# A change to a kernel

A Trainium2 kernel in raw Bass. Each change is traced through the code before it is run; then its result is given, and at the end why.

## The inputs

From the reference program:

~~~python
D_MODEL = 1024
BATCH = 1
SEQ = 1024
DEPTH = 2
DEC_BATCH = 8
DEC_SEQ = 8
PAST_LEN = 512
PAGE_SIZE = 128
N_META = 16
BLOCK = 128
N_EVEN = (DEPTH + 1) // 2
N_ODD = DEPTH // 2
H_A = 8
DH_A = 64
W_A = H_A * DH_A
SB_BIAS_LO = 5.0
SB_BIAS_HI = 9.0
H_B = 8
DH_B = 64
W_B = H_B * DH_B
R_DECAY = 64
R_ICLR = 64
R_GATE = 128
B_COLS = 3 * W_B + R_DECAY + R_ICLR + R_GATE
AB_COLS = 3 * W_A + B_COLS
H_C = 4
DK_C = 128
DV_C = 256
QK_C = H_C * DK_C
V_C = H_C * DV_C
CONV_W = 4
C_COLS = 2 * QK_C + V_C + 2 * H_C + V_C
D_FF = math.ceil(8 * D_MODEL / 3 / 256) * 256
RMS_EPS = 1e-6
GN_EPS = 64e-5
kernel_name = 'sb_rwkv7_mlstm_hybrid_step'
~~~

The reference program's inputs, by name, type and shape:

~~~text
x_prompt: float32 [1, 1024, 1024]
x_sample: float32 [8, 8, 1024]
cache_k: float32 [1, 40, 128, 8, 64]
cache_v: float32 [1, 40, 128, 8, 64]
page_table: int32 [8, 4]
state_wkv: float32 [1, 8, 8, 64, 64]
state_shift: float32 [1, 8, 1792]
state_mlstm_c: float32 [1, 8, 4, 128, 256]
state_mlstm_n: float32 [1, 8, 4, 128]
state_mlstm_m: float32 [1, 8, 4]
state_conv: float32 [1, 8, 3, 1024]
meta_tokens: float32 [16, 1024]
g_mix_pre: float32 [2, 1024]
g_mix_post: float32 [2, 1024]
g_ffn_pre: float32 [2, 1024]
g_ffn_post: float32 [2, 1024]
w_in_ab: float32 [1, 1024, 3328]
w_out_ab: float32 [1, 1024, 1024]
sb_bias: float32 [1, 8]
rwkv_mu: float32 [1, 1792]
rwkv_w0: float32 [1, 512]
rwkv_w_decay_up: float32 [1, 64, 512]
rwkv_a0: float32 [1, 512]
rwkv_w_iclr_up: float32 [1, 64, 512]
rwkv_w_gate_up: float32 [1, 128, 512]
rwkv_k_k: float32 [1, 512]
rwkv_k_a: float32 [1, 512]
rwkv_r_k: float32 [1, 512]
rwkv_ln_w: float32 [1, 512]
rwkv_ln_b: float32 [1, 512]
w_in_c: float32 [1, 1024, 3080]
conv_w: float32 [1, 4, 1024]
conv_b: float32 [1, 1024]
mlstm_b_i: float32 [1, 4]
mlstm_b_f: float32 [1, 4]
mlstm_norm_w: float32 [1, 1024]
w_out_c: float32 [1, 1024, 1024]
w_ffn_gate: float32 [2, 1024, 2816]
w_ffn_up: float32 [2, 1024, 2816]
w_ffn_down: float32 [2, 2816, 1024]
~~~

## The kernel

This version passes the check below. Parts that the changes do not touch are left out, as marked.

~~~python
# ... lines 1 to 4 stand in the diff
ALU = mybir.AluOpType
ACT = mybir.ActivationFunctionType
F32 = mybir.dt.float32
F32R = mybir.dt.float32r
I32 = mybir.dt.int32
ds = bass.ds
P = 128
D_MODEL = 1024
KT = D_MODEL // P
N_META, SEQ = 16, 1024
TP = N_META + SEQ
NSEQ, LSEQ = 8, 8
TS = NSEQ * LSEQ
T = TP + TS
NCH = 3
CW = T // NCH
NH, DH = 8, 64
NPAIR = NH // 2
# ... lines 23 to 34 left out
class Stage:
# ... lines 36 to 59 left out
    def pool_dma_sem(self, name):
        return self.nc.alloc_semaphore(name=f"{self.name}_{name}")
# ... lines 62 to 76 left out
def part_waits(engine, parted):
    engine.sem_inc(parted, 1)
# ... lines 79 to 161 left out
class Operand:
# ... lines 163 to 186 left out
    def parts_on_act(self, act):
        plain = self.gain is None
        if not plain:
            act.wait_ge(self.eps_set, 1)
            for ch in range(NCH):
                act.wait_ge(self.summed, ch + 1)
                act.activation(self.rstd[:, chunk(ch)], self.banks(ch), ACT.Ln, bias=self.eps[:, 0:1],
# ... lines 194 to 233 left out
class Sums:
# ... lines 235 to 247 left out
    def on_act(self, act):
        act.wait_ge(self.eps_set, 1)
        for ch in range(NCH):
            at = self.rstd[:, chunk(ch)]
            if self.by is None:
                act.wait_ge(self.summed, ch + 1)
                act.activation(at, self.banks(ch), ACT.Ln, bias=self.eps[:, 0:1], scale=1.0 / D_MODEL
# ... lines 255 to 257 left out
            else:
                act.wait_ge(self.weighed, 2 * ch + 2)
                t = self.by[:, ch, :]
                act.activation(t, t, ACT.Ln, bias=self.eps[:, 0:1], scale=1.0 / D_MODEL).then_inc(self.log_done, 1)
# ... lines 262 to 275 left out
class Added:
# ... lines 277 to 287 left out
    def on_act(self, act, between):
# ... lines 289 to 291 left out
        def root(ch):
            at = self.rstd[:, chunk(ch)]
            act.wait_ge(self.summed, ch + 1)
            act.activation(at, self.bank, ACT.Ln, bias=self.eps[:, 0:1], scale=1.0 / D_MODEL).then_inc(self.log_done, 1)
# ... lines 296 to 347 left out
def project_added(nc, name, c, x, w, n_tiles, store, edge, width):
    n = n_tiles // 2
    ends = slice(TP - LSEQ, T)
    with Stage(nc, name) as s:
# ... lines 352 to 358 left out
        stored = [s.pool_dma_sem(f"stored{p}") for p in range(2)]
# ... lines 360 to 458 left out
def project_heads(nc, name, c, hi, lo, w, mix, rstd, move=None):
    n = KT // 2
    with Stage(nc, name) as s:
# ... lines 462 to 486 left out
        def _(act):
# ... lines 488 to 493 left out
            def copy_out(u):
# ... lines 495 to 497 left out
                for ch in range(NCH):
                    act.wait_ge(unit_done[p], i * 3 + (ch + 1))
                    act.activation(mix[:, u, chunk(ch)], ps[:, p, ch, 0:CW], ACT.Copy).then_inc(copied[p], 1)
# ... lines 501 to 505 left out
            for k in range(KT):
                act.activation(hi[:, k, :], mix[:, k, :], ACT.Copy).then_inc(x_hi_done, 1)
# ... lines 508 to 516 left out
        def _(dve):
# ... lines 518 to 530 left out
            for k in range(KT):
                dve.wait_ge(x_hi_done, k + 1)
                dve.tensor_tensor(lo[:, k, :], mix[:, k, :], hi[:, k, :].bitcast(F32), ALU.subtract
# ... lines 534 to 881 left out
def project_and_prepare(nc, c, a, o, x, xT, x_dram, qk_out, prep, edge, shift_in, carry, mix):
# ... lines 883 to 912 left out
    with Stage(nc, "ab") as s:
# ... lines 914 to 926 left out
        log_w, iclr, gate, cum = (mix[:, k, :] for k in range(4))
# ... lines 928 to 936 left out
        k_stored, stored = s.pool_dma_sem("k_stored"), s.pool_dma_sem("stored")
# ... lines 938 to 975 left out
        def _(pool):
# ... lines 977 to 983 left out
            def tokens(kv, src, i):
# ... lines 985 to 991 left out
            for i in range(NPAIR):
                pool.wait_ge(act_done, ACTS("gate2", i))
                store(prepared(5, 1, i), mix[:, 2:3, :])
# ... lines 995 to 1001 left out
                tokens("k", k_tok, i)
# ... lines 1003 to 1005 left out
                tokens("v", v_tok, i)
# ... lines 1007 to 1085 left out
        def _(act):
# ... lines 1087 to 1105 left out
            def tokens(i, name, dst):
# ... lines 1107 to 1130 left out
            with act.Fori(0, NPAIR) as i:
# ... lines 1132 to 1134 left out
                for ch in range(NCH):
                    copy_out(nth(i, 0), 0, ch)
                    evict(i, f"decay{ch}", log_w, ACT.Sigmoid, bias=par[:, W0, :])
# ... lines 1138 to 1140 left out
                for ch in range(NCH):
                    copy_out(nth(i, 1), 1, ch)
                    evict(i, f"iclr{ch}", iclr, ACT.Sigmoid, bias=par[:, A0, :])
# ... lines 1144 to 1167 left out
                for ch in range(NCH):
                    copy_out(nth(i, 4), 0, ch)
                    tokens(i, f"kT{ch}", k_tok)
# ... lines 1171 to 1173 left out
                for ch in range(NCH):
                    copy_out(nth(i, 5), 1, ch)
                    tokens(i, f"vT{ch}", v_tok)
        @block.vector
        def _(dve):
# ... lines 1179 to 1215 left out
            with dve.Fori(0, NPAIR) as i:
                g2 = mix[:, ds(i + NPAIR, 1), :]
# ... lines 1218 to 1260 left out
                                              op0=ALU.mult, op1=ALU.mult))
                dve.wait_ge(dve_done, DVE("kk_unit", i))
                step(dve.scalar_tensor_tensor(out=be_ka[:, 0, :], in0=al_ro[:, 0, :], scalar=-1.0, in1=iclr,
                                              op0=ALU.mult, op1=ALU.mult))
                dve.wait_ge(dve_done, DVE("be_base", i))
                step(dve.tensor_tensor(al_ro[:, 0, :], al_ro[:, 0, :], log_w, ALU.mult))
                step(dve.tensor_tensor(be_ka[:, 0, :], be_ka[:, 0, :], cum, ALU.mult))
                mine = carry[:, ds(i, 1), :]
                e_of = small_e[:, :].unsqueeze(1)
                step(dve.tensor_tensor(mine[:, :, 0:7], e_of[:, :, E_AT:E_AT + 7], e_of[:, :, M_AT + 1:M_AT + 8], ALU.mult))
                step(dve.tensor_tensor(mine[:, :, 7:8], e_of[:, :, EM_AT:EM_AT + 1], e_of[:, :, M_AT:M_AT + 1], ALU.mult))
                step(dve.tensor_copy(mine[:, :, 8:17], e_of[:, :, E_AT + 7:E_AT + 16]))
                split(nth(i, 6), 0)
                for ch in range(NCH):
                    dve.wait_ge(pe_done, PE(f"bonus{ch}", i))
                    step(dve.tensor_tensor(g2[:, :, chunk(ch)], extra[:, 1:2, in_bank], raw[:, 2:3, chunk(ch)], ALU.mult))
# ... lines 1277 to 1283 stand in the diff
        q_diag = s.sb("q_diag", [P, NPAIR, NSEQ, 2, LSEQ])
        WIN = 2 * NH * LSEQ
        q_pad, w_pad = s.sb("q_pad", [P, NPAIR, NSEQ * WIN + 16]), s.sb("w_pad", [P, NSEQ, NPAIR * P + 16])
        q_flat = q_pad[:, :, :].rearrange("p k n -> p (k n)")
        w_flat = w_pad[:, :, :].rearrange("p b n -> p (b n)")
        v_sb = s.sb("v_new", [TS, NH * DH])
        bias8, bias_row = s.sb("bias8", [P, NH]), s.sb("bias_row", [P, NSEQ, NH, LSEQ])
        table = s.sb("table", [1, NSEQ * N_PAGES], I32)
        k_page, v_page = s.sb("k_page", [P, 2, NSEQ, NH * DH]), s.sb("v_page", [P, 2, NSEQ, NH * DH])
        kT = s.sb("kT", [P, 2, NPAIR, P])
        z, e = s.sb("z", [P, W]), s.sb("e", [P, W])
        soft, later, w = s.sb("soft", [P, W]), s.sb("later", [P, W]), s.sb("w", [P, W])
        z_ps = s.ctx.enter_context(nc.psum_tensor("atts_z_ps", [P, 2, W], F32))
        sum_ps = s.ctx.enter_context(nc.psum_tensor("atts_sum_ps", [P, W], F32))
        out_ps = s.ctx.enter_context(nc.psum_tensor("atts_out_ps", [P, NPAIR, NSEQ, 2, LSEQ], F32))
        t_ps = s.ctx.enter_context(nc.psum_tensor("atts_t_ps", [P, 2, NPAIR, P], F32))
# ... lines 1300 to 1305 stand in the diff
            s.sem(n) for n in ("z_mm", "z_scaled", "z_capped", "exp_done", "log_done", "sp_max"))
        sums_mm, later_done, w_done, att_done, pv_mm = (s.sem(n) for n in
                                                        ("sums_mm", "later_done", "w_done", "att_done", "pv_mm"))
        sp_masked, att_masked, out_done, parted = (s.sem(n) for n in ("sp_masked", "att_masked", "out_done", "parted"))
        block = s.block()
        seq_mask = c["same_seq_earlier"][:, :].rearrange("k (b t) -> k b t", t=LSEQ)
        @block.sync
        def _(sp):
            sp.dma_start(table[:, :], page_table.rearrange("(o b) n -> o (b n)", o=1)).then_inc(table_in, 16)
            for x, row in ((q, 0), (k_new, NPAIR)):
                sp.dma_start(x[:, :, :], proj[row * P:(row + NPAIR) * P, TP:].rearrange("(k p) t -> p k t", p=P)
                             ).then_inc(inputs, 16)
            sp.dma_start(v_sb[:, :], v_new).then_inc(inputs, 16)
            sp.dma_start(bias8[:, :], bias[0:1, :].to_broadcast([P, NH])).then_inc(inputs, 16)
            sp.wait_ge(table_in, 16)
            def page(j, b):
                return ds(sp.value_load(table[0:1, ds((b + 1) * N_PAGES - 1 - j, 1)], min_val=0,
                                        max_val=cache_k.shape[0] - 1), 1)
            with sp.Fori(0, N_PAGES // 2) as i:
                for slot in range(2):
                    sp.wait_ge(kT_done, i * (2 * NSEQ) + (slot + 1) * NSEQ)
                    part_waits(sp, parted)
                    for b in range(NSEQ):
                        sp.dma_start(k_page[:, slot, b, :],
                                     cache_k[page(i * 2 + slot, b)].rearrange("o t h d -> (o t) (h d)")
                                     ).then_inc(k_in[slot][b], 16)
                    sp.wait_ge(pv_mm, i * 2 + (slot + 1))
                    part_waits(sp, parted)
                    for b in range(NSEQ):
                        sp.dma_start(v_page[:, slot, b, :],
                                     cache_v[page(i * 2 + slot, b)].rearrange("o t h d -> (o t) (h d)")
                                     ).then_inc(v_in[slot][b], 16)
        @block.gpsimd
        def _(pool):
            pool.memset(q_diag[:, :, :, :, :], 0.0).then_inc(q_zero, 1)
# ... lines 1341 to 1346 stand in the diff
                pe.wait_ge(sp_max, n + 1)
                if not later_too:
                    pe.wait_ge(sp_masked, NH)
                if later_too:
                    pe.wait_ge(w_done, n)
                mm = pe.matmul(sum_ps[0:keys, :], c["neg_tri"][0:keys, 0:keys], soft[0:keys, :], start=True,
                               stop=not later_too)
                if later_too:
                    pe.wait_ge(later_done, n)
                    mm = pe.matmul(sum_ps[0:keys, :], c["neg_ones"][:, 0:keys], later[:, :], start=False, stop=True)
                mm.then_inc(sums_mm, 1)
            pe.sem_inc(pv_mm, 1)
            pe.wait_ge(inputs, 64)
            pe.wait_ge(q_set, 2)
            for hp in range(NPAIR):
                mm = pe.matmul(z_ps[0:TS, 1, :].rearrange("k (b c) -> k b c", b=NSEQ)[:, :, hp * 16:hp * 16 + 16],
                               k_new[:, hp, :], q_diag[:, hp, :, :, :].rearrange("p b h t -> p b (h t)"),
# ... lines 1364 to 1409 left out
        def _(dve):
# ... lines 1411 to 1436 left out
            dve.wait_ge(pads_zero, 1)
# ... lines 1438 to 1459 left out
            for hh in range(2):
                rows = slice(64 * hh, 64 * hh + 64)
                dve.tensor_copy(mix[rows, 0:NPAIR, TP:].rearrange("p k (b t) -> p k b t", t=LSEQ),
                                out_ps[rows, :, :, hh, :]).then_inc(out_done, 1)
        @block.scalar
        def _(act):
            load_exp_ln(nc, act)
            act.sem_inc(kT_done, 2 * NSEQ)
            def weights(n, keys):
                act.wait_ge(z_capped, n + 1)
                act.activation(e[0:keys, :], e[0:keys, :], ACT.Exp).then_inc(exp_done, 1)
                act.wait_ge(exp_done, n + 1)
                act.activation(e[0:keys, :], e[0:keys, :], ACT.Ln, bias=1.0).then_inc(log_done, 1)
                act.wait_ge(w_done, n + 1)
                if keys < P:
                    act.activation(w[0:keys, :], w[0:keys, :], ACT.Exp).then_inc(att_done, 1)
                else:
                    act.activation(w_pad[:, :, 0:NPAIR * P].rearrange("k b (p n) -> k b p n", n=P)[:, :, :, 0:16],
                                   w[:, :].rearrange("k (b p n) -> k b p n", b=NSEQ, n=16), ACT.Exp).then_inc(att_done, 1)
            def copies(i):
                for b in range(NSEQ):
                    act.wait_ge(turned, i * NSEQ + (b + 1))
# ... lines 1482 to 1487 stand in the diff
BLOCK = 16
LEVELS = (4, 5, 6)
def level_masks(pool, levels, made):
    for k, l in enumerate(LEVELS):
        size = 2 << l
        half = size // 2
        m = levels[:, k, :].rearrange("t (b s) -> t b s", s=size)
        pool.memset(m, 1.0).then_inc(made, 1)
        pool.wait_ge(made, 4 * k + 1)
        pool.affine_select(out=m, in_=m, compare_op=ALU.is_ge, fill=0.0, base=0,
                           pattern=[[-size, P // size], [0, size]], channel_multiplier=1).then_inc(made, 1)
        pool.wait_ge(made, 4 * k + 2)
        pool.affine_select(out=m, in_=m, compare_op=ALU.is_ge, fill=0.0, base=half - 1,
                           pattern=[[size, P // size], [0, size]], channel_multiplier=-1).then_inc(made, 1)
        pool.wait_ge(made, 4 * k + 3)
        pool.memset(m[:, :, 0:half], 0.0).then_inc(made, 1)
def dense(dram):
    return dram[:, 0:P * P].rearrange("q (t s) -> t q s", s=P)
def diagonal(dram):
# ... lines 1507 to 1513 stand in the diff
    if part == 0:
        engine.memset(blocks[:, 0:BLOCK * BLOCK:BLOCK + 1], 1.0).then_inc(done, 1)
    for k in BLOCK_PARTS[part]:
        rows = BLOCK - 1 - k
        of = scratch[:, 0:rows * k].rearrange("z (i j) -> z i j", j=k)
        engine.wait_ge(done, n + 2 * k - 1)
        engine.tensor_tensor(of, z[:, k + 1:BLOCK, k:k + 1].to_broadcast([BLOCKS, rows, k]),
                             z[:, k:k + 1, 0:k].to_broadcast([BLOCKS, rows, k]), ALU.mult).then_inc(done, 1)
        engine.wait_ge(done, n + 2 * k)
        engine.tensor_tensor(z[:, k + 1:BLOCK, 0:k], z[:, k + 1:BLOCK, 0:k], of, ALU.add).then_inc(done, 1)
    if part == len(BLOCK_PARTS) - 1:
        engine.wait_ge(done, n + BLOCK_OPS - 1)
        engine.tensor_copy(turned.rearrange("z (i j) -> z i j", j=BLOCK), z.rearrange("z i j -> z j i")).then_inc(done, 1)
BLOCKS = 4 * P // BLOCK
def weave(plan, *streams):
    for which in plan:
        next(streams[which])
def attention_and_rwkv(nc, c, a, o, qk_in, v_tokens, bias, prep, carry, mix, strict_d, t_d, u_d):
# ... lines 1532 to 1535 left out
    levels_of = [(), LEVELS, LEVELS, LEVELS, LEVELS] * NPAIR
    problems = [[(N, hh) for N in tiles for hh in range(2)] for tiles in groups]
    group_of = {N: g for g, tiles in enumerate(groups) for N in tiles}
    tile_order = [N for tiles in groups for N in tiles]
    previous = dict(zip(tile_order[1:], tile_order))
    rows_of = [r for _, r in TILES] * NPAIR
    col_of = [slice(at, at + r) for at, r in TILES] * NPAIR
    def halves(g):
        return len(problems[g]) // 2
    def pair_of(N):
        return N // NT
    def is_sample(N):
        return N % NT == SAMPLE
    def alike(g):
        tiles = groups[g]
        if rows_of[tiles[0]] == rows_of[tiles[-1]]:
            return [(0, 2 * len(tiles), tiles[0])]
        return [(2 * k, 2 * k + 2, N) for k, N in enumerate(tiles)]
    def part_of(g, h):
# ... lines 1555 to 1568 stand in the diff
        for k in range(max(len(inverse), len(tiles))):
            for items in inverse[k:k + 1] + tiles[k:k + 1] + blocks[k:k + 1]:
                r_steps += items
    r_steps = [("st_in", 0, 0), ("st_in", 0, 1)] + r_steps
    SPACING = 3
    def spread(at, items):
        for item in items:
            r_steps.insert(at, item)
            at = min(at + SPACING, len(r_steps))
    for i in range(NPAIR):
        r_steps.insert(r_steps.index(("x", NT * i + SAMPLE)) - SPACING, ("seq", NT * i + SAMPLE))
        sample_out = [("states_out", i, k) for k in range(2)] + [("state_saved", i)]
        if i + 1 < NPAIR:
            sample_out += [("st_in", i + 1, k) for k in range(2)]
        spread(r_steps.index(("s", NT * i + SAMPLE)) + SPACING, sample_out)
        post = [("mean", i, ch) for ch in range(NCH)] + [("sq", i)] + [("var", i, ch) for ch in range(NCH)]
        at = r_steps.index(("s", NT * i + LAST)) + 1
        spread(at, post[:1] + [("state_out", i)] + post[1:] + [("rstd", i), ("fin", i)])
    G = 512
    steps = []
    blocks = [(N_META + G, 8), (N_META, 4)]
    for i in range(NPAIR):
        for hh in range(2):
            for q0, top in blocks:
                for kt in range(top, -1, -1):
                    lo = max(0, N_META + P * (kt - 1) - q0) if kt else 0
                    steps.append((i, hh, q0, G, kt, lo, kt > 0 and N_META + P * (kt - 1) >= q0, kt == 0))
            steps.append((i, hh, 0, N_META, 0, 0, True, True))
    NS = len(steps)
    PAIR_STEPS = NS // NPAIR
    HEAD_STEPS = PAIR_STEPS // 2
    first = [n == 0 or steps[n - 1][7] for n in range(NS)]
    diag_at = [sum(st[6] for st in steps[:n]) for n in range(NS)]
# ... lines 1602 to 1612 stand in the diff
    for item in r_steps:
        kind = item[0]
        if kind == "gather":
            g = item[1]
            pe_n += [f"m{g}.{q}" for q in range(len(problems[g]))]
            dve_n += [f"m{g}.{q}" for q in range(len(problems[g]))]
        elif kind == "tokens":
            g = item[1]
            pe_n += [f"tok{N}" for N in groups[g]]
            act_n += [f"tok{N}" for N in groups[g]]
        elif kind == "strict":
            g = item[1]
            pe_n += [f"n0{g}", f"n{g}"]
            dve_n += [f"n{g}.{z}" for z in range(len(alike(g)))]
        elif kind == "p":
            _, g, l = item
            pe_n += [f"p{g}.{l}.{h}" for h in range(halves(g))]
# ... lines 1630 to 1634 left out
        elif kind in ("x", "sa"):
# ... lines 1636 to 1638 left out
            if is_sample(N) and kind == "sa":
# ... lines 1640 to 1649 left out
        elif kind == "st_in":
            pe_n += [f"st_in{item[1]}.{item[2]}"]
            dve_n += [f"st_in{item[1]}.{item[2]}"]
        elif kind == "state_out":
            pe_n += [f"state_out{item[1]}"]
            act_n += [f"state_out{item[1]}.{hh}" for hh in range(2)]
        elif kind == "mean":
            pe_n += [f"mean{item[1]}.{item[2]}"]
# ... lines 1658 to 1660 left out
        elif kind == "var":
            pe_n += [f"var{item[1]}.{item[2]}"]
# ... lines 1663 to 1667 left out
        elif kind == "states_out":
            pe_n += [f"states_out{item[1]}.{item[2]}"]
            dve_n += [f"states_out{item[1]}.{item[2]}.{hh}" for hh in range(2)]
    PE, ACTS, DVE = Steps(*pe_n), Steps(*act_n), Steps(*dve_n)
    def last_of(what, g):
        return f"{what}{g}.{levels_of[g][-1]}.{halves(g) - 1}"
# ... lines 1674 to 1677 left out
    with Stage(nc, "mixers") as s:
# ... lines 1679 to 1687 left out
        nn, p1 = s.sb("nn", [P, 2, 4, P]), s.sb("p1", [P, 4, P])
        blocks, turned = s.sb("blocks", [BLOCKS, BLOCK * BLOCK]), s.sb("turned", [BLOCKS, BLOCK * BLOCK])
        share = s.sb("share", [BLOCKS, BLOCK * BLOCK // 4])
# ... lines 1691 to 1707 left out
        sp_, later, w = s.sb("sp", [P, 2, G]), s.sb("later", [P, 3, G]), s.sb("w", [P, 2, G])
# ... lines 1709 to 1718 left out
        parted, levels_made = s.sem("parted"), s.sem("levels_made")
        empty, strict_out, blocks_in = s.sem("empty"), s.sem("strict_out"), s.sem("blocks_in")
        blocks_done, blocks_out, tu_in = s.sem("blocks_done"), s.sem("blocks_out"), s.sem("tu_in")
        prep_in, gate_loaded, state_in = s.sems("prep_in", 2), s.sem("gate_loaded"), s.sem("state_in")
        state_stored, states_stored = s.pool_dma_sem("state_stored"), s.pool_dma_sem("states_stored")
# ... lines 1724 to 1733 left out
        def _(sp):
            with nc.allow_non_contiguous_dma("a column of gains"):
                sp.dma_start(ln_w[:, :], a["rwkv_ln_w"][0].rearrange("(k p) -> p k", p=P)).then_inc(once_in, 16)
            sp.dma_start(bias8[:, :], bias[0:1, :].to_broadcast([P, NH])).then_inc(bias_in, 16)
# ... lines 1738 to 1751 left out
            def load_prep(i):
                sp.dma_start(be_ka[:, i % 2, :, :], prepared(i, 2, 2)).then_inc(prep_in[i % 2], 16)
                sp.dma_start(al_ro[:, i % 2, :, :], prepared(i, 0, 2)).then_inc(prep_in[i % 2], 16)
                sp.dma_start(v_feat[:, i % 2:i % 2 + 1, :], prepared(i, 4, 1)).then_inc(prep_in[i % 2], 16)
            def load_gate(i):
                sp.dma_start(gate[:, :].unsqueeze(1), prepared(i, 5, 1)).then_inc(gate_loaded, 16)
            def load_states(i):
                for hh in range(2):
                    sp.dma_start(state_sq[pair(hh), :, pair(hh)],
                                 a["state_wkv"][0][:, 2 * i + hh:2 * i + hh + 1].rearrange("b o v k -> v (b o) k")
                                 ).then_inc(state_in, 16)
            def strict_blocks(g):
# ... lines 1764 to 1767 left out
                sp.dma_start(dense(strict_d), nn[:, g % 2, :, :]).then_inc(strict_out, 16)
                if g:
                    sp.wait_ge(blocks_out, 32 * g)
                sp.wait_ge(strict_out, 16 * (g + 1))
                part_waits(sp, parted)
                sp.dma_start(blocks.rearrange("z (i j) -> z i j", j=BLOCK), diagonal(strict_d)).then_inc(blocks_in, 16)
            def inverse_blocks(g):
                if g:
                    sp.wait_ge(tu_in, 32 * g)
                sp.wait_ge(blocks_done, BLOCK_OPS * (g + 1))
                part_waits(sp, parted)
                for dram, of in ((t_d, blocks), (u_d, turned)):
                    sp.dma_start(diagonal(dram), of.rearrange("z (i j) -> z i j", j=BLOCK)).then_inc(blocks_out, 16)
                if g >= 2:
                    sp.wait_ge(pe_done, PE(f"sa{groups[g - 2][-1]}"))
                sp.wait_ge(blocks_out, 32 * (g + 1))
# ... lines 1784 to 1803 stand in the diff
                    if kind == "strict":
                        strict_blocks(item[1])
                    elif kind == "block" and item[2] == last_part:
                        inverse_blocks(item[1])
                    elif kind == "st_in" and item[2] == 1 and item[1] + 1 < NPAIR:
                        sp.wait_ge(pe_done, PE(f"st_in{item[1]}.1"))
                        part_waits(sp, parted)
                        load_states(item[1] + 1)
                    elif kind == "y" and item[1] % NT == LAST and pair_of(item[1]) + 2 < NPAIR:
                        sp.wait_ge(pe_done, PE(f"y{item[1]}"))
                        part_waits(sp, parted)
                        load_prep(pair_of(item[1]) + 2)
                    elif kind == "fin" and item[1] + 1 < NPAIR:
                        sp.wait_ge(dve_done, DVE(f"gated{item[1]}"))
                        part_waits(sp, parted)
                        load_gate(item[1] + 1)
                    yield
            def attention_steps():
                for t, part in s_steps:
# ... lines 1823 to 1837 left out
        def _(pool):
            pool.memset(nn[:, :, :, :], 0.0).then_inc(empty, 1)
            pool.memset(state_sq[:, :, :], 0.0).then_inc(once_zero, 1)
            pool.memset(al_seq_all[:, :], 0.0).then_inc(once_zero, 1)
            for hh in range(2):
                pool.wait_ge(once_zero, 2 + hh)
                pool.memset(k_in[pair(1 - hh), hh, :], 0.0).then_inc(once_zero, 1)
            pool.wait_ge(once_zero, 4)
            for k, m in enumerate(("up_to", "earlier", "up_to")):
                pool.tensor_copy(masks[:, k, :], c[m][:, :]).then_inc(once_zero, 1)
                pool.tensor_copy(s_masks[:, k, :], c["same_seq_" + m][:, :]).then_inc(once_zero, 1)
            level_masks(pool, levels, levels_made)
            def rwkv_steps():
                for item in r_steps:
                    if item[0] == "block":
                        if item[2] == 0:
# ... lines 1854 to 1860 stand in the diff
                        for hh in range(2):
                            pool.dma_start(o["wkv_prompt"][0, 0, 2 * i + hh], state_o[pair(hh), :]
                                           ).then_inc(state_stored, 16)
                    elif item[0] == "state_saved":
                        i = item[1]
                        pool.wait_ge(dve_done, DVE(f"states_out{i}.1.1"))
                        part_waits(pool, parted)
                        for hh in range(2):
                            pool.dma_start(o["wkv_sample"][0][:, 2 * i + hh].rearrange("b v k -> v b k"),
                                           states_o[pair(hh), :, :]).then_inc(states_stored, 16)
                    yield
            def mask(n, x, ready, masked_x):
                pool.wait_ge(ready, n + 1)
                keys, lo, width, k0 = shape(n)
                pool.tensor_tensor(x[0:keys, lo:lo + keys], x[0:keys, lo:lo + keys], c["earlier"][0:keys, 0:keys],
                                   ALU.mult).then_inc(masked_x, 1)
            def attention_steps():
                for t, part in s_steps:
# ... lines 1879 to 1908 left out
        def _(pe):
# ... lines 1910 to 1920 left out
            def gather(g):
# ... lines 1922 to 1935 left out
            def strict(g):
# ... lines 1937 to 1941 left out
                if g >= 2 and levels_of[g - 2]:
# ... lines 1943 to 1953 left out
            def tokens(g):
                if g and levels_of[g - 1]:
# ... lines 1956 to 1964 left out
            def half_products(g, l):
                slot = g % 2
                for h, N in enumerate(groups[g]):
# ... lines 1968 to 1974 left out
                    for q in (2 * h, 2 * h + 1):
                        mm = pe.matmul(ps[0:L, B_M + h, (q % 2) * P:(q % 2) * P + L], nn[0:L, slot, q, 0:L],
# ... lines 1977 to 2016 left out
            def sa_step(N, g, slot, k, L):
                pe.wait_ge(act_done, ACTS(f"x{N}"))
                if levels_of[g]:
# ... lines 2020 to 2027 left out
            def y_step(N, slot, k, L, cn):
# ... lines 2029 to 2031 left out
                pe.wait_ge(act_done, ACTS(f"sa{N}"))
# ... lines 2033 to 2067 left out
            def rwkv_steps():
                last_use = []
                for item in r_steps:
                    kind = item[0]
                    if kind == "strict":
                        strict(item[1])
                    elif kind == "gather":
                        g = item[1]
                        post_bank(last_use)
                        gather(g)
                        last_use = [(DVE, f"m{g}.{len(problems[g]) - 1}")]
                    elif kind == "tokens":
                        tokens(item[1])
# ... lines 2081 to 2087 left out
                    elif kind in ("x", "sa", "y", "s"):
# ... lines 2089 to 2093 left out
                        elif kind == "sa":
# ... lines 2095 to 2099 left out
                    elif kind == "st_in":
# ... lines 2101 to 2106 left out
                        last_use = [(DVE, f"st_in{i}.{k}")]
                    elif kind == "state_out":
# ... lines 2109 to 2113 left out
                        last_use = [(ACTS, f"state_out{i}.1")]
                    elif kind == "states_out":
# ... lines 2116 to 2122 left out
                        last_use = [(DVE, f"states_out{i}.{k}.1")]
                    elif kind in ("mean", "var"):
                        _, i, ch = item
                        post_bank(last_use)
                        pe.wait_ge(act_done, ACTS(f"y{NT * i + LAST}" if kind == "mean" else f"sq{i}"))
                        part_waits(pe, parted)
                        src = y[:, i % 2, :] if kind == "mean" else tmp
                        pe.matmul(post_ps[:, in_bank], c["pair_ones"][:, :], src[:, chunk(ch)], start=True, stop=True
                                  ).then_inc(pe_done, 1)
                        last_use = [(DVE, f"centre{i}.{ch}") if kind == "mean" else (ACTS, f"ln{i}.{ch}")]
# ... lines 2133 to 2183 left out
            def attention_steps():
                for t, part in s_steps:
# ... lines 2186 to 2196 left out
        def _(act):
# ... lines 2198 to 2202 left out
            def rwkv_steps():
                for item in r_steps:
                    kind = item[0]
                    if kind == "tokens":
# ... lines 2207 to 2220 left out
                    elif kind == "sa":
                        N = item[1]
                        L = rows_of[N]
                        act.wait_ge(pe_done, PE(f"sa{N}"))
# ... lines 2225 to 2234 left out
                    elif kind == "state_out":
                        i = item[1]
                        act.wait_ge(pe_done, PE(f"state_out{i}"))
# ... lines 2238 to 2247 left out
                    elif kind == "var":
                        _, i, ch = item
                        act.wait_ge(pe_done, PE(f"var{i}.{ch}"))
                        step(act.activation(tmp[:, chunk(ch)], post_ps[:, in_bank], ACT.Ln, bias=gn_eps[:, :],
# ... lines 2252 to 2257 left out
            def attention_steps():
                for t, part in s_steps:
                    if part == 0 and t < NS:
# ... lines 2261 to 2265 left out
                        act.activation(zs[0:keys, t % 3, lo:width], att[0:keys, Z, lo:width], ACT.Identity,
                                       scale=DH ** -0.5, bias=bias8[0:keys, head:head + 1]).then_inc(z_scaled, 1)
                    if part == 1 and t < NS:
# ... lines 2269 to 2273 left out
                        act.activation(x, x, ACT.Ln, bias=1.0).then_inc(log_done, 1)
# ... lines 2275 to 2283 left out
        def _(dve):
            def step(ins):
                ins.then_inc(dve_done, 1)
            def gather(g):
# ... lines 2288 to 2296 left out
            def strict(g):
                if g >= 2:
                    dve.wait_ge(strict_out, 16 * (g - 1))
                    if levels_of[g - 2]:
                        dve.wait_ge(pe_done, PE(last_of("p", g - 2)))
                dve.wait_ge(pe_done, PE(f"n{g}"))
                for q0, q1, N in alike(g):
                    L, q_n = rows_of[N], q1 - q0
                    mask = c["same_seq_later_row"] if is_sample(N) else c["later_row"]
                    step(dve.tensor_tensor(nn[0:L, g % 2, q0:q1, 0:L],
# ... lines 2307 to 2329 left out
            def next_state(N):
# ... lines 2331 to 2336 left out
                    dve.wait_ge(dve_done, DVE(f"s_add{N}"))
                    step(dve.tensor_tensor(states[:, :, :], states[:, :, :],
                                           carry[:, i, 9:17].unsqueeze(2).to_broadcast([P, NSEQ, P]), ALU.mult))
                    return
                scale = carry[:, i, 7:8] if n == 0 else carry[:, i, 8:9] if n == LAST else carry[:, i, n - 1:n]
                if n == 0:
                    if i:
                        dve.wait_ge(pe_done, PE(f"state_out{i - 1}"))
                    moved_in = ps[:, B_X, S_AT:S_AT + P]
                else:
                    step(dve.tensor_tensor(state[:, :], ps[:, B_X, S_AT:S_AT + P], state[:, :], ALU.add))
                    dve.wait_ge(dve_done, DVE(f"s_add{N}"))
                    moved_in = state[:, :]
                step(dve.scalar_tensor_tensor(out=state[:, :], in0=moved_in, scalar=scale, in1=c["pair_ones"][:, :],
                                              op0=ALU.mult, op1=ALU.mult))
            dve.sem_inc(dve_done, 1)
            dve.memset(gn_eps[:, :], GN_EPS).then_inc(once_done, 1)
# ... lines 2354 to 2360 stand in the diff
                    kind = item[0]
                    if kind == "gather":
                        gather(item[1])
                    elif kind == "strict":
                        strict(item[1])
                    elif kind == "p":
                        off_diagonal(item[1], item[2])
                    elif kind == "d":
                        level(item[1], item[2])
                    elif kind == "seq":
                        N = item[1]
                        i, g = pair_of(N), group_of[N]
                        if i:
                            dve.wait_ge(pe_done, PE(f"s{N - NT}"))
                        else:
                            dve.wait_ge(prep_in[0], 48)
                        step(dve.tensor_copy(al_seq_diag, al_ro[:, i % 2, 0, TP:T].rearrange("p (b t) -> p b t", t=LSEQ)))
                        dve.wait_ge(act_done, ACTS(f"tok{N}"))
                        per_seq(v_seq, tok[0:TS, g % 2, groups[g].index(N), 2, :])
                    elif kind == "sa" and is_sample(item[1]):
                        dve.wait_ge(act_done, ACTS(f"sa{item[1]}"))
# ... lines 2382 to 2384 left out
                    elif kind == "st_in":
                        _, i, k = item
                        dve.wait_ge(pe_done, PE(f"st_in{i}.{k}"))
                        if i:
                            dve.wait_ge(pe_done, PE(f"states_out{i - 1}.1"))
                        step(dve.tensor_copy(states[:, 4 * k:4 * k + 4, :],
                                             post_ps[:, :].rearrange("k (b v) -> k b v", v=P)))
                    elif kind == "mean":
                        _, i, ch = item
                        dve.wait_ge(pe_done, PE(f"mean{i}.{ch}"))
                        step(dve.scalar_tensor_tensor(out=y[:, i % 2, chunk(ch)], in0=post_ps[:, in_bank], scalar=-1.0 / DH,
                                                      in1=y[:, i % 2, chunk(ch)], op0=ALU.mult, op1=ALU.add))
                    elif kind == "fin":
# ... lines 2398 to 2400 left out
                        dve.wait_ge(pe_done, PE(f"var{i}.2"))
# ... lines 2402 to 2407 left out
                        step(dve.tensor_tensor(mix[:, i + NPAIR, :], yi, mix[:, i + NPAIR, :], ALU.add))
                    elif kind == "states_out":
                        _, i, k = item
                        dve.wait_ge(pe_done, PE(f"states_out{i}.{k}"))
# ... lines 2412 to 2417 left out
            def attention_steps():
                for t, part in s_steps:
                    if part == 0 and 0 <= t - 5 < NS and steps[t - 5][7]:
# ... lines 2421 to 2423 left out
                        dve.tensor_copy(mix[pair(hh), i, q0:q0 + width], att[pair(hh), O, 0:width]).then_inc(out_done, 1)
# ... lines 2425 to 2451 left out
HC, DK, DV = 4, 128, 256
QK_TILES = 2 * HC * DK // P
V_TILES = HC * DV // P
CONV_W = 4
BIG = 1e30
N_ENDS = len(TILES) - 1 + NSEQ
def project_og_and_gates(nc, c, x, w_og, og_out, w, b_i, b_f, m_in, o, cols, rows, ends, mix, edge, conv_state, conv_in,
# ... lines 2459 to 2470 left out
    with Stage(nc, "og") as s:
# ... lines 2472 to 2476 left out
        x_i, x_f, a_f, e_f, bcum, m_t, w_end = (mix[0:HC, k, :] for k in range(7))
# ... lines 2478 to 2481 left out
        bias = s.sb("bias", [HC, 2])
# ... lines 2483 to 2486 left out
        og_stored = [s.pool_dma_sem(f"stored{p}") for p in range(2)]
# ... lines 2488 to 2499 left out
        def _(sp):
# ... lines 2501 to 2508 left out
            with nc.allow_non_contiguous_dma("a few values for each head"):
                sp.dma_start(bias[:, 0:1], b_i.rearrange("(h o) -> h o", o=1)).then_inc(loaded, 16)
                sp.dma_start(bias[:, 1:2], b_f.rearrange("(h o) -> h o", o=1)).then_inc(loaded, 16)
# ... lines 2512 to 2593 left out
        def _(act):
# ... lines 2595 to 2619 left out
            act.activation(e_f, e_f, ACT.Ln, bias=1.0).then_inc(l_done, 1)
# ... lines 2621 to 2631 left out
        def _(dve):
# ... lines 2633 to 2676 left out
            step("f_bias", dve.tensor_scalar(x_f, x_f, bias[:, 1:2], None, ALU.add))
# ... lines 2678 to 2685 left out
            step("g", dve.scalar_tensor_tensor(out=x_i, in0=x_i, scalar=bias[:, 0:1], in1=bcum, op0=ALU.add,
# ... lines 2687 to 2729 left out
def mlstm(nc, c, qk, vd, og, conv_w, conv_b, conv_in, norm_w, c_in, n_in, cols, rows, ends, n_out, o, mix):
# ... lines 2731 to 2776 left out
    with Stage(nc, "mlstm") as s:
# ... lines 2778 to 2797 left out
        once_in, once, parted = s.sem("once_in"), s.sem("once"), s.sem("parted")
        x_in, v_in, og_in, c_loaded, pad_done = (s.sem(n) for n in ("x_in", "v_in", "og_in", "c_in", "pad"))
        pe_done, act_done, dve_done = s.sem("pe_done"), s.sem("act_done"), s.sem("dve_done")
        stored, saved = s.pool_dma_sem("stored"), s.sem("saved")
# ... lines 2802 to 2951 left out
        def _(act):
# ... lines 2953 to 2964 left out
            with act.Fori(0, HC) as i:
# ... lines 2966 to 2968 left out
                for x in range(2):
                    step(act.activation(cv[:, x, 0:CONV], xp[:, x, 0:CONV], ACT.Identity, scale=par[:, 0, x:x + 1],
                                        bias=par[:, CONV_W, x:x + 1]))
# ... lines 2972 to 2994 left out
                step(act.activation(rstd[:, :].unsqueeze(2), mv[:, :, 1:2], ACT.Ln, bias=eps[:, :]))
# ... lines 2996 to 2998 left out
        def _(dve):
# ... lines 3000 to 3045 left out
            with dve.Fori(0, HC) as i:
# ... lines 3047 to 3095 left out
                for g in range(len(GROUPS)):
                    dve.wait_ge(pe_done, PE(f"turn{g}", i))
                    for x in range(2):
                        for in_bank, tokens in pieces(g):
                            step(dve.scalar_tensor_tensor(
                                out=mix[:, ds(i * 2 + x, 1), tokens], in0=ps[:, 2 * g + x:2 * g + x + 1, in_bank],
                                scalar=par[:, CONV_W + 1, x:x + 1], in1=gate[:, x:x + 1, tokens],
                                op0=ALU.mult, op1=ALU.mult))
def program(nc, a, o):
    dram = lambda name, shape: nc.dram_tensor(name, shape, F32).ap()
    qk_ab, prep = dram("qk_ab", [2 * NPAIR * P, T]), dram("rwkv_prep", [NPAIR * 6 * P, T])
    block_drams = [dram(n, [4, P * P + P]) for n in ("rwkv_strict", "rwkv_t", "rwkv_u")]
    qkv, og = dram("qkv_proj", [(QK_TILES + V_TILES) * P, T]), dram("og_proj", [V_TILES * P, T])
    with ExitStack() as whole:
# ... lines 3110 to 3112 left out
        mix = sb(whole, "mix", [P, KT, T])
# ... lines 3114 to 3116 left out
        x_dram = dram("x_saved", [D_MODEL, T]).rearrange("(k p) t -> p k t", p=P)
        def operand(ctx, name, src, gain):
            hi, lo = sb(ctx, f"{name}_hi", [P, KT, T], F32R), sb(ctx, f"{name}_lo", [P, KT, T], F32R)
            return Operand(src, gain, hi, lo, mix)
        def parts(ctx, name):
            return sb(ctx, f"{name}_hi", [P, KT, T], F32R), sb(ctx, f"{name}_lo", [P, KT, T], F32R)
        def output_and_ffn(layer, w_out, xT, rstd, move=None):
            with ExitStack() as ctx:
                hi, lo = parts(ctx, f"heads{layer}")
                project_heads(nc, f"out{layer}", c, hi, lo, w_out, mix, rstd, move=move)
            with ExitStack() as ctx:
                hi, lo = parts(ctx, f"ffn_in{layer}")
                x = Added(xT, mix, rstd, gain("g_mix_post", layer), gain("g_ffn_pre", layer), hi, lo)
                ffn(nc, f"ffn{layer}", c, x, a["w_ffn_gate"][layer], a["w_ffn_up"][layer],
                    a["w_ffn_down"][layer], mix)
        constants(nc, c)
        with ExitStack() as layer:
            carry = sb(layer, "carry", [P, NPAIR, 17])
            with ExitStack() as ctx:
                shift_in = sb(ctx, "shift_in", [P, B_TILES, NSEQ])
                rows_to_features(nc, "shift_in", c, [(0, a["state_shift"][0])], B_TILES, NSEQ, shift_in)
                xT = sb(ctx, "xT0", [P, KT, T])
                load_tokens(nc, c, a, xT, gains)
                edge = sb(ctx, "shift_edge", [P, B_TILES, NSEQ + 1])
                x = operand(ctx, "pre0", xT, a["g_mix_pre"][0])
                project_and_prepare(nc, c, a, o, x, xT, x_dram, qk_ab, prep, edge, shift_in, carry, mix)
                features_to_rows(nc, "shift", c, edge, B_TILES, NSEQ + 1,
# ... lines 3144 to 3150 stand in the diff
        output_and_ffn(0, a["w_out_ab"][0], xT, rstd, move=(xT[:, :, :], x_dram))
        with ExitStack() as layer:
            edge = sb(layer, "conv_edge", [P, QK_TILES + V_TILES, NSEQ + 1, CONV_W - 1])
            conv_in = sb(layer, "conv_in", [P, QK_TILES, NSEQ * (CONV_W - 1)])
            n_in, n_out = sb(layer, "n_in", [P, 1, NSEQ * HC]), sb(layer, "n_out", [P, 1, (NSEQ + 1) * HC])
            cols, rows = sb(layer, "gate_cols", [P, 3, len(TILES), HC]), sb(layer, "gate_rows", [HC, 2, T])
            ends = sb(layer, "gate_ends", [HC, N_ENDS])
            w = a["w_in_c"][0]
            with ExitStack() as ctx:
                hi, lo = parts(ctx, "pre1")
                x = Added(xT, mix, rstd, gain("g_ffn_post", 0), gain("g_mix_pre", 1), hi, lo)
                gates_at, og_at = (QK_TILES + V_TILES) * P, (QK_TILES + V_TILES) * P + 2 * HC
                project_added(nc, "qk", c, x, w[:, 0:gates_at], QK_TILES + V_TILES, qkv, edge, CONV_W - 1)
                project_og_and_gates(nc, c, x, w[:, og_at:], og, w[:, gates_at:og_at], a["mlstm_b_i"][0], a["mlstm_b_f"][0],
                                     a["state_mlstm_m"][0], o, cols, rows, ends, mix, edge,
                                     a["state_conv"][0].rearrange("b t n -> (b t) n"), conv_in,
                                     a["state_mlstm_n"][0].rearrange("b h k -> (b h) k"), n_in)
            mlstm(nc, c, qkv[0:QK_TILES * P, :], qkv[QK_TILES * P:, :], og, a["conv_w"][0], a["conv_b"][0], conv_in,
                  a["mlstm_norm_w"][0],
                  a["state_mlstm_c"][0], n_in, cols, rows, ends, n_out, o, mix)
# ... lines 3171 to 3173 left out
        store_added(nc, c, xT, mix, rstd, gain("g_ffn_post", 1), o)
# ... lines 3175 to 3184 left out
def kernel(**inputs):
    import numpy as np
    import concourse.bacc as bacc
    from concourse.bass_utils import run_bass_kernel_spmd
# ... lines 3189 to 3200 left out
~~~

## The check

Each version is built for the chip and then run in the instruction-level simulator with its race detector on. The run must end, and the outputs must be finite and agree with the reference within bounds. A version can fail by a data race, a semaphore race, a deadlock, NaN or inf, wrong values, a read of memory that it has not written, or a refusal by the build. The simulator fills memory that was never written with NaN and refuses most reads of bytes that still belong to an earlier tile.

## Change 1, to the kernel above

~~~diff
--- before.py
+++ after.py
@@ -1,4 +1,5 @@
 from contextlib import ExitStack
+from itertools import accumulate
 from math import exp
 import concourse.bass as bass
 from concourse import mybir
@@ -1277,7 +1278,7 @@
                     dve.wait_ge(dve_done, DVE(f"bonus{ch}", i))
                     step(dve.scalar_tensor_tensor(out=g2[:, :, chunk(ch)], in0=g2[:, :, chunk(ch)], scalar=par[:, LN_B, :],
                                                   in1=mix[:, 2:3, chunk(ch)], op0=ALU.add, op1=ALU.mult))
-def attention_sample(nc, c, proj, v_new, cache_k, cache_v, page_table, bias, mix):
+def attention_sample(nc, c, proj, v_new, cache_k, cache_v, page_table, bias, mix, block_drams):
     W = NSEQ * NH * LSEQ
     with Stage(nc, "atts") as s:
         q, k_new = s.sb("q", [P, NPAIR, TS]), s.sb("k_new", [P, NPAIR, TS])
@@ -1300,6 +1301,7 @@
         inputs, q_zero, q_set, bias_set, later_zero = (s.sem(n) for n in
                                                        ("inputs", "q_zero", "q_set", "bias_set", "later_zero"))
         table_in, q_padded, pads_zero = s.sem("table_in"), s.sem("q_padded"), s.sem("pads_zero")
+        matrices_zero = s.pool_dma_sem("matrices_zero")
         k_in, v_in = ([s.sems(f"{x}{slot}_in", NSEQ) for slot in range(2)] for x in "kv")
         turned, kT_done = s.sem("turned"), s.sem("kT_done")
         z_mm, z_scaled, z_capped, exp_done, log_done, sp_max = (
@@ -1341,6 +1343,11 @@
             pool.memset(q_pad[:, :, :], 0.0).then_inc(pads_zero, 1)
             pool.memset(later[:, :], 0.0).then_inc(later_zero, 1)
             pool.memset(w_pad[:, :, :], 0.0).then_inc(pads_zero, 1)
+            pool.wait_ge(pads_zero, 2)
+            part_waits(pool, parted)
+            for dram in block_drams:
+                pool.dma_start(dense(dram), w_pad[:, 0, 0:4 * P].rearrange("t (q s) -> t q s", s=P)
+                               ).then_inc(matrices_zero, 16)
         @block.tensor
         def _(pe):
             def sums(n, keys, later_too):
@@ -1482,6 +1489,8 @@
                     act.activation(kT[:, b % 2, :, :], t_ps[:, b % 2, :, :], ACT.Copy).then_inc(kT_done, 1)
             weights(0, TS)
             act.wait_ge(pads_zero, 2)
+            part_waits(act, parted)
+            act.wait_ge(matrices_zero, 48)
             with act.Fori(0, N_PAGES) as i:
                 copies(i)
                 weights(i + 1, P)
@@ -1507,7 +1516,7 @@
     return (dram.rearrange("q (b r) -> (q b) r", r=BLOCK * P + BLOCK)[:, 0:BLOCK * P]
             .rearrange("z (i c) -> z i c", c=P)[:, :, 0:BLOCK])
 BLOCK_OPS = 2 * (BLOCK - 2) + 2
-BLOCK_PARTS = [range(1, 4), range(4, 7), range(7, 11), range(11, 15)]
+BLOCK_PARTS = [range(k, k + 2) for k in range(1, BLOCK - 1, 2)]
 def invert_blocks(engine, blocks, turned, scratch, done, g, part):
     z = blocks.rearrange("z (i j) -> z i j", j=BLOCK)
     n = BLOCK_OPS * g
@@ -1555,14 +1564,15 @@
         return 0 if len(alike(g)) == 1 else h
     last_part = len(BLOCK_PARTS) - 1
     blocks_of = [[("block", g, part) for part in range(last_part + 1)] for g in range(len(groups))]
-    r_steps = [("strict", 0), ("gather", 0), ("tokens", 0)] + blocks_of[0] + [("strict", 1)] + blocks_of[1]
+    r_steps = [("strict", 0), ("gather", 0), ("tokens", 0)] + blocks_of[0] + [("strict", 1)]
+    r_steps += blocks_of[1][0:1] + [("gather", 1), ("tokens", 1)] + blocks_of[1][1:]
     for g in range(1, len(groups) + 1):
         inverse, blocks = [], []
         if g < len(groups):
             ahead = [("strict", g + 1)] if g + 1 < len(groups) else []
-            inverse = [[("gather", g), ("tokens", g)] + ahead] + [[("p", g, l), ("d", g, l)] for l in levels_of[g]]
+            inverse = [([("gather", g), ("tokens", g)] if g > 1 else []) + ahead] + [[("p", g, l), ("d", g, l)] for l in levels_of[g]]
         if g + 1 < len(groups):
-            blocks = [[], [], []] + [blocks_of[g + 1][0:1], blocks_of[g + 1][1:2], blocks_of[g + 1][2:]]
+            blocks = [[], []] + [blocks_of[g + 1][k:k + 2] for k in range(0, last_part + 1, 2)]
         tiles = []
         for N in groups[g - 1]:
             tiles += [[("x", N)], [("sa", N)], [("y", N), ("s", N)]]
@@ -1602,11 +1612,15 @@
     sum_at = [sum(not st[7] for st in steps[:n]) for n in range(NS)]
     block_at = [sum(st[7] for st in steps[:n]) for n in range(NS)]
     s_steps = [(t, part) for t in range(NS + 6) for part in range(3)]
+    weight = {"gather": 3, "tokens": 2, "strict": 2, "p": 1, "d": 2, "x": 1, "sa": 1, "y": 1, "s": 1, "st_in": 1, "states_out": 1,
+             "state_out": 1, "mean": 1, "var": 1}
+    shares = [{("tokens", 0): 10, ("strict", 1): 8}.get(item[0:2], weight.get(item[0], 0)) for item in r_steps]
+    shares = list(accumulate(shares))
     plan = []
     done = 0
     for k in range(len(r_steps)):
         plan.append(0)
-        upto = len(s_steps) * (k + 1) // len(r_steps)
+        upto = len(s_steps) * shares[k] // shares[-1]
         plan += [1] * (upto - done)
         done = upto
     pe_n, act_n, dve_n = [], [], []
@@ -1784,20 +1798,16 @@
                 part_waits(sp, parted)
                 for x, dram in enumerate((t_d, u_d)):
                     sp.dma_start(tu[:, g % 2, :, x, :], dense(dram)).then_inc(tu_in, 16)
-            load_prep(0)
-            load_states(0)
-            sp.wait_ge(empty, 1)
-            for dram in (strict_d, t_d, u_d):
-                sp.dma_start(dense(dram), nn[:, 0, :, :]).then_inc(empty, 16)
             load_k(0, 0)
             load_q(0)
+            load_prep(0)
             load_v(0, 0)
+            load_states(0)
             load_k(0, 1)
             load_v(0, 1)
             load_prep(1)
             load_q(1)
             load_gate(0)
-            sp.wait_ge(empty, 1 + 48)
             def rwkv_steps():
                 for item in r_steps:
                     kind = item[0]
@@ -1854,7 +1864,7 @@
                             pool.wait_ge(blocks_in, 16 * (item[1] + 1))
                             part_waits(pool, parted)
                         invert_blocks(pool, blocks, turned, share, blocks_done, item[1], item[2])
-                    elif item[0] == "mean" and item[2] == 0:
+                    elif item[0] == "state_out":
                         i = item[1]
                         pool.wait_ge(act_done, ACTS(f"state_out{i}.1"))
                         part_waits(pool, parted)
@@ -2354,7 +2364,7 @@
             dve.wait_ge(once_done, 1)
             dve.wait_ge(once_in, 16)
             dve.wait_ge(once_zero, 10)
-            dve.wait_ge(empty, 49)
+            dve.wait_ge(empty, 1)
             dve.wait_ge(levels_made, 4 * len(LEVELS))
             def rwkv_steps():
                 for item in r_steps:
@@ -3144,7 +3154,7 @@
                                  [(0, o["shift_prompt"][0]), (1, o["shift_sample"][0])])
             v_tokens = o["v_prompt"][0, 0].rearrange("t h d -> t (h d)")
             attention_sample(nc, c, qk_ab, o["v_sample"][0].rearrange("b t h d -> (b t) (h d)"), a["cache_k"][0],
-                             a["cache_v"][0], a["page_table"], a["sb_bias"], mix)
+                             a["cache_v"][0], a["page_table"], a["sb_bias"], mix, block_drams)
             attention_and_rwkv(nc, c, a, o, qk_ab, v_tokens, a["sb_bias"], prep, carry, mix, *block_drams)
         xT = sb(whole, "xT", [P, KT, T])
         rstd = sb(whole, "rstd", [P, T])
~~~

### Trace

1. Hunks in order.
- An import of `accumulate`.
- `attention_sample` gains `block_drams`, a semaphore `matrices_zero`, and three gpsimd DMAs from `w_pad` into the DRAM matrices. ACT waits for 48 on the new semaphore.
- `BLOCK_PARTS` goes from 4 parts to 7.
- `r_steps` places `gather 1` and `tokens 1` inside the blocks of group 1. The `blocks` list of a loop is regrouped.
- `plan` is weighted through `shares`.
- SP loses the zeroing DMAs and two waits on `empty`, and its loads are reordered.
- The pool store of `state_o` moves from item `mean 0` to `state_out`.
- DVE waits for `empty` 1 in place of 49.
- The caller passes `block_drams`.

2. Shapes of the new DMAs. `w_pad` is [128, 8, 4*128+16], and `w_pad[:, 0, 0:4 * P]` is 512 columns, viewed as [128, 4, 128]. `dense(dram)` takes `dram[:, 0:P * P]` of [4, 16512] as [t=128, q=4, s=128]. The shapes agree and the last dim is contiguous. Both sides are F32, so there is no cast, and SBUF to DRAM is legal from gpsimd.

3. Does the zeroing cover what is read later? `diagonal` has r = 16*128+16 = 2064 and 8*2064 = 16512. Its largest offset is 7*2064 + 15*128 + 15 = 16383, inside the first 16384 elements, and `dense` reads exactly those.

4. Is `w_pad` zero when read? The memsets of `q_pad` and `w_pad` each add 1 to `pads_zero`; the pool then runs `pool.wait_ge(pads_zero, 2)`. Both must have finished. The Trainium skill's GPSIMD page warns that consecutive pool instructions are no barrier, and a wait on the producer's semaphore is what it asks for. That is present.

5. Can ACT overwrite `w_pad` under the DMA? The first such write is `weights(1, P)` in the Fori. `weights(0, TS)` has keys = 64 < P and writes `w`, not `w_pad`. Between them stands `act.wait_ge(matrices_zero, 48)`, and 3 DMAs * 16 = 48 is the total, so no partial count satisfies it. The DMA page says only the full count means that data has landed. PE also only reads `w_pad`. `parted` exists in this stage. The pool reaches the DMAs after its own memsets alone, so ACT cannot hang here.

6. DRAM order towards the next stage: ACT has seen 48 before its loop, so the zeros are in DRAM long before `attention_sample` ends; the stage's closing lines are left out. The first new writer is `sp.dma_start(diagonal(t_d)...)` or `dense(strict_d)`, in the following stage.

7. Removed waits on `empty`. `pool.memset(nn...)` adds 1, and DVE now waits for 1 before writing `nn`. SP reads `nn` in `strict_blocks` after DVE's strict work (the waits are among left-out lines), hence also after the memset. Does `load_states(0)` lose order against `pool.memset(state_sq...)`? In the old text it stood before `sp.wait_ge(empty, 1)`, and that memset follows the `nn` one, so neither removed wait ever covered it. The shift in position leaves its order to whatever stands in lines 1738 to 1751.

8. Load reordering: `load_prep` uses `prep_in`, `load_states` uses `state_in`; each keeps its own counts (prep 48 for slot 0). `load_prep(1)` uses slot 1's semaphore.

9. Block parts: k in range(1, 15, 2) gives (1,2), (3,4), ..., (13,14): seven parts covering 1 to 14 once. Part 0 does the memset (done n+1). k=1 waits n+1, makes n+2, waits n+2, makes n+3. k=7 waits n+13. k=14 waits n+27 and ends at n+29. Part 6 waits n+29 and copies to n+30 = BLOCK_OPS. SP tests `item[2] == last_part`, now 6.

10. Are all parts emitted? `blocks_of[g+1][k:k+2]` for k = 0, 2, 4, 6 gives 2+2+2+1 items; with two empties the length is 6. The tiles list has 3 entries per tile, and with four problems per group (`nn` has 4) two tiles give 6. Positions 0 to 5 are all visited. For g=1 `inverse[0]` is just `[("strict", 2)]`, and `gather 1`, `tokens 1` appear once.

11. Order in `r_steps`: strict 0, gather 0, tokens 0, block 0.0-0.6, strict 1, block 1.0, gather 1, tokens 1, block 1.1-1.6, strict 2. PE, ACT and DVE have no printed work for a block item, so PE and ACT see the same start as before: strict 1, gather 1, tokens 1, strict 2. SP still sees strict 0, inverse 0, strict 1, inverse 1.

12. Waits against later items? `inverse_blocks(g)` waits for `sa` of the last tile in group g-2. In loop g-1 that `sa` is at position 4, block part 6 at position 5. `strict_blocks(g)` waits blocks_out 32*g from `inverse_blocks(g-1)`, which lies at position 5 of the preceding loop. `seq` inserted at x minus 3 may shift past an `s` or a block. It needs `tok{N}`, emitted a loop earlier, or PE's `s{N-NT}`, a pair earlier, so it still waits backwards.

13. Does the spread still place `state_out i` before the next pair's first `s`? After s of LAST come mean 0, block 6, gather, then state_out, then tokens, strict, x, sa, y, s. DVE's wait on `state_out{i-1}` looks backwards.

14. Pool store: formerly at `mean 0`, an item before `state_out`, a forward wait. At `state_out` it waits `ACTS(f"state_out{i}.1")`, named from that same item, whose PE and ACT work precedes. One such item per pair, so the two DMAs per pair remain. `state_saved` is independent of it.

15. Plan: `item[0:2]` equals ("tokens", 0) or ("strict", 1) for those two-tuples only. `shares[-1]` is positive, and the last trip gives upto = len(s_steps), so every attention step is emitted; zero weights add none. Every printed generator yields once per item. Could a different weave make a cycle? With waits pointing backwards in the common order, any weave is acyclic; the attention steps' own waits are mostly left out.

16. Weighing: one extra semaphore and no extra SBUF. No printed line gives a fault. The riskiest access is the gpsimd DMA reading `w_pad` while ACT later writes it, closed by `act.wait_ge(matrices_zero, 48)`. The residual risk is an unseen forward wait under the new weave. The forecast is a pass.

Verdict before the run: it passes the check (chance of passing: 84 in 100).

### Result

The version passed the check. It also gave the right result on a Trainium2 chip.

## Why change 1 passed

A near version deadlocked:

~~~text
DeadlockException: Deadlock detected!
simulate(): machine quiescent with 9 timeline(s) still parked — deadlock:
  Core 0: PL waits for ACT, ACT waits for PE, PE waits for PL.
  The program has branches, so an instruction said to be still to come may never run.
  Core 0: PL is stuck at I-4772 (EventSemaphore, just before kernel.py:1872): mixers_act_done (Sem243) is 90 and must be >= 92. ACT I-10558 (Activation, kernel.py:2251) would add 1, but comes 1 instruction after I-10557, where ACT is stuck; 98 more instructions would add to it.
[cut]
~~~

From that version to this one:

~~~diff
--- before.py
+++ after.py
@@ -1865,5 +1865,5 @@
                             part_waits(pool, parted)
                         invert_blocks(pool, blocks, turned, share, blocks_done, item[1], item[2])
-                    elif item[0] == "mean" and item[2] == 0:
+                    elif item[0] == "state_out":
                         i = item[1]
                         pool.wait_ge(act_done, ACTS(f"state_out{i}.1"))
~~~

It most easily breaks where Pool stores the prompt state. The store waits on `ACTS(f"state_out{i}.1")`, which ACT performs only at item `state_out`. The `post` list puts `("mean", i, 0)` first, and `spread` inserts `state_out` up to three positions later (`at = min(at + SPACING, len(r_steps))`). Hung on `mean`, the wait looks forward: Pool stops while PE and ACT must still get through the items and attention steps in between.

The near version, which differs in that one condition, shows the result. Pool is parked with `mixers_act_done` at 90, needing 92; the next two ACT counts are, likely, `state_out{i}.0` and `.1`. ACT waits for PE, and PE waits for Pool. Likely PE needs a Pool mask of an attention step woven into that interval; those PE and Pool lines are left out.

`elif item[0] == "state_out":` moves Pool's wait behind all its earlier work, so, as far as the printed lines show, what it awaits depends only on that item and earlier ones. The rule comes from the code and message: a queue that waits on a later item's result must owe the engines that produce it no work that they need before that result.

The kernel before the change held the same forward wait and passed. Its even `plan` likely put no needed mask in the gap; the weights in `shares` likely did. No run isolates that.

The trace in hindsight. Step 14 decided it: it names the old placement "a forward wait" and the new one as following the PE and ACT work. Its words "an item before `state_out`" are true of an earlier item but leave out the distance: `spread` with `SPACING = 3` sets `state_out` up to three positions after `mean 0`, as step 13's own list shows. Step 16 ranked the `w_pad` DMA as riskiest; the near run shows that this wait was the place that broke. Steps 6, 7, 13 and 15 rested partly on left-out lines: the stage end, lines before the loads, the grouping and the attention waits. The simulator pass settles their doubts for that check, including the order of `load_states(0)` against the `state_sq` memset and the cycle under the new weave. The chip run gave the right result.

To carry over. When a change reweights the interleaving of instruction streams, find each wait hung on an item earlier than the one that produces its count, and check whether the waiting engine owes any work in between to the engines that produce it.
